# A change to a kernel

A Trainium2 kernel in Tile. Each change is traced through the code before it is run; then its result is given, and at the end why.

## The inputs

From the reference program:

~~~python
D_MODEL = 1024
BATCH = 1
SEQ = 1024
DEPTH = 1
CHUNK = 64
NORM_EPS = 1e-6
BRANCH_WIDTH = D_MODEL // 2
N_BRANCH = 3
GLA_HEADS = 4
GLA_DK = BRANCH_WIDTH // GLA_HEADS
GLA_DV = BRANCH_WIDTH // GLA_HEADS
GLA_RANK = 16
GLA_GATE_NORM = 16.0
S5_GROUP_CH = 16
S5_GROUPS = BRANCH_WIDTH // S5_GROUP_CH
S5_STATE = 64
S5_WIDTH = S5_GROUPS * S5_GROUP_CH
ML_HEADS = 4
ML_DH = BRANCH_WIDTH // ML_HEADS
ML_CONV = 4
D_FF = 2816
FFN_CONV = 3
GLA_QK = GLA_HEADS * GLA_DK
GLA_V = GLA_HEADS * GLA_DV
ML_W = ML_HEADS * ML_DH
IN_SPLITS = (GLA_QK, GLA_QK, GLA_V, GLA_RANK, GLA_V, S5_WIDTH,
             ML_W, ML_W, ML_W, ML_HEADS, ML_HEADS, ML_W, N_BRANCH * D_MODEL)
D_IN = sum(IN_SPLITS)
SPLIT_POINTS = tuple(int(v) for v in np.cumsum(IN_SPLITS)[:-1])
kernel_name = "hybrid_gla_s5_mlstm_convffn"
~~~

The reference program's inputs, by name, type and shape:

~~~text
x: float32 [1, 1024, 1024]
norm_mix_pre: float32 [1, 1024]
norm_mix_post: float32 [1, 1024]
norm_ffn_pre: float32 [1, 1024]
norm_ffn_post: float32 [1, 1024]
w_in: float32 [1, 1024, 7704]
gla_w_gk: float32 [1, 16, 512]
gla_b_gk: float32 [1, 512]
gla_norm: float32 [1, 128]
gla_w_proj: float32 [1, 512, 1024]
s5_a_re: float32 [1, 32, 64]
s5_a_im: float32 [1, 32, 64]
s5_log_dt: float32 [1, 32]
s5_b_re: float32 [1, 32, 64, 16]
s5_b_im: float32 [1, 32, 64, 16]
s5_c_re: float32 [1, 32, 16, 64]
s5_c_im: float32 [1, 32, 16, 64]
s5_d: float32 [1, 32, 16]
s5_w_glu: float32 [1, 512, 512]
s5_b_glu: float32 [1, 512]
s5_w_proj: float32 [1, 512, 1024]
ml_conv_w: float32 [1, 4, 1024]
ml_conv_b: float32 [1, 1024]
ml_b_i: float32 [1, 4]
ml_b_f: float32 [1, 4]
ml_w_proj: float32 [1, 512, 1024]
w_out: float32 [1, 1024, 1024]
ffn_w_up: float32 [1, 1024, 2816]
ffn_w_gate: float32 [1, 1024, 2816]
ffn_conv_w: float32 [1, 3, 2816]
ffn_conv_b: float32 [1, 2816]
ffn_w_down: float32 [1, 2816, 1024]
~~~

## The kernel

This version passes the check below. Parts that the changes do not touch are left out, as marked.

~~~python
import math
from contextlib import ExitStack
import concourse.bass as bass
import concourse.tile as tile
from concourse import mybir
from concourse._compat import with_exitstack
from concourse.masks import make_identity
F32 = mybir.dt.float32
F32R = mybir.dt.float32r
I32 = mybir.dt.int32
AF = mybir.ActivationFunctionType
ALU = mybir.AluOpType
AX = mybir.AxisListType
PSUM = bass.MemoryType.PSUM
DRAM = bass.MemoryType.DRAM
S = 1024
D = 1024
W = 512
RAW = 1
H = 4
DH = 128
# ... lines 22 to 25 left out
C_MQ, C_MK, C_MV, C_MI, C_MF, C_MO, C_G = 2576, 3088, 3600, 4112, 4116, 4120, 4632
@with_exitstack
def hybrid_layer(ctx: ExitStack, tc: tile.TileContext, a, out, dbg=None):
    nc = tc.nc
    pe, dve, act, pool, sync = nc.tensor, nc.vector, nc.scalar, nc.gpsimd, nc.sync
    const = ctx.enter_context(tc.tile_pool(name="const", bufs=1))
    wpool = ctx.enter_context(tc.tile_pool(name="w", bufs=2))
    small = ctx.enter_context(tc.tile_pool(name="small", bufs=4))
    ps2 = ctx.enter_context(tc.tile_pool(name="ps2", bufs=2, space=PSUM))
    ps1 = ctx.enter_context(tc.tile_pool(name="ps1", bufs=1, space=PSUM))
    dram = ctx.enter_context(tc.tile_pool(name="dram", bufs=1, space=DRAM))
    def big():
        return ps2.tile([128, 2, 512], F32, tag="z", name="z")
    def bank(shape):
        return ps1.tile(shape, F32, tag="m", name="m", bufs=3)
    wide = [False]
    def bank2(shape):
        if wide[0]:
            return bank(shape)
        return ps1.tile(shape, F32, tag="q", name="q", bufs=1)
# ... lines 46 to 50 left out
    act.activation(warm, neghalf, AF.Square)
    pow_ins = []
    def rstd_of(ssq, n, width):
        r = small.tile([128, n], F32, tag="rstd", name="rstd")
        pool.tensor_scalar(r, ssq, 1.0 / width, EPS, op0=ALU.mult, op1=ALU.add)
        pow_ins.append(pool.tensor_tensor(r, r, neghalf[:, 0:n], op=ALU.pow))
        return r
    def after(first, then):
        tc.add_manual_dep(then.ins, first.ins.name,
                          mybir.DependencyInfo(mybir.DependencyClass.NoSync, mybir.DependencyReason.DATA),
                          reason="order")
    chain = [False]
    tail = {}
    def ordered(eng, ins):
        if chain[0]:
            if eng in tail:
                after(tail[eng], ins)
# ... lines 68 to 75 stand in the diff
        for dst, src in srcs(raw):
            sync.dma_start(dst, src)
        if late is None:
            split(hi, lo, raw)
        else:
            late.append((hi, lo, raw))
        return hi, lo
# ... lines 83 to 91 left out
    def wide_tile(w, c0, n):
        return load_w(lambda raw: [(raw, w[:, c0:c0 + n].rearrange("(k p) c -> p k c", p=128))],
                      w.shape[0] // 128, n)
    def chan_major(wt, i, xh, xl, ps=None, ns=(0, 1)):
        hi, lo = wt
        nk = hi.shape[1]
        if ps is None:
            ps = big()
        c = slice(i * 128, (i + 1) * 128)
        for k in range(nk):
            for p, (l, r) in enumerate(((hi, xh), (hi, xl), (lo, xh))):
# ... lines 103 to 117 stand in the diff
    y_dram = [dram.tile([128, S], F32, name=f"y{j}") for j in range(4)]
    o_dram = [[dram.tile([128, S], F32, name=f"o{b}_{j}") for j in range(H)] for b in range(3)]
    x1_dram = [dram.tile([128, D], F32, name=f"x1_{i}") for i in range(8)]
    ustack, phase1 = ExitStack(), ExitStack()
    up = ustack.enter_context(tc.tile_pool(name="u", bufs=1, reuse_waits="tile"))
    uk = [tuple(up.tile([128, 4, S], F32R, name=f"u{kh}{q}") for q in "hl") for kh in range(2)]
    evp = phase1.enter_context(tc.tile_pool(name="ev", bufs=2))
    s5p = phase1.enter_context(tc.tile_pool(name="s5", bufs=1))
    mc = phase1.enter_context(tc.tile_pool(name="mc", bufs=1))
    gp = phase1.enter_context(tc.tile_pool(name="g", bufs=14))
    def g(shape, dt=F32):
        return gp.tile(shape, dt, tag="g", name="g")
    def q4(shape):
        return s5p.tile(shape, F32, tag="q4", name="q4", bufs=9)
# ... lines 132 to 136 left out
    def transpose_split(src, hi_of, lo_of, first=None):
        for hf in range(2):
            ps = bank([128, 4, 128])
            for k in range(4):
                ins = pe.transpose(ps[:, k, :], src[:, (hf * 4 + k) * 128:(hf * 4 + k + 1) * 128], ident)
                if first is not None:
                    after(first, ins)
            split(hi_of(hf), lo_of(hf), ps)
    def tok_mm(wt, i, lhs, put, c0, to=None):
        hi, lo = wt
        ps = big()[:, 0, 0:hi.shape[2]] if to is None else to([128, hi.shape[2]])
        for k in range(8):
# ... lines 149 to 155 stand in the diff
        def put(i, c0, ps):
            n = min(ps.shape[1], W - c0)
            t = evp.tile([128, n], F32, tag="ev", name="ev")
            ordered("act", act.copy(t, ps[:, 0:n]))
            sync.dma_start(dst[i, :, c0:c0 + n], t)
            if n < ps.shape[1]:
                ordered("act", act.copy(lif[:, i, :], ps[:, n:]))
        return put
    lif = mc.tile([128, 8, 24], F32, name="lif")
    VN = 268
    def load_x(i):
        xt = g([128, D])
        for hf in range(2):
            c = slice(hf * 512, (hf + 1) * 512)
# ... lines 170 to 175 left out
    for hf in range(2):
        c = slice(hf * 512, (hf + 1) * 512)
# ... lines 178 to 184 left out
    def norm(i):
        if 0 < i < 5:
            xts.append(load_x(i + 3))
        xn = g([128, D])
        ssq = small.tile([128, 1], F32, tag="ssq", name="ssq")
        ordered("act", act.activation(xn, xts[i], AF.Square, accum_out=ssq))
        r = rstd_of(ssq, 1, D)
        ordered("dve", dve.scalar_tensor_tensor(out=xn, in0=xts[i], scalar=r[:, 0:1], in1=gain,
                                                op0=ALU.mult, op1=ALU.mult))
        xns.append(xn)
    def chunks(w, ks):
        hi, lo, raw = w
        for k in ks:
            split(hi[:, k:k + 2, :], lo[:, k:k + 2, :], raw[:, k:k + 2, :])
# ... lines 199 to 201 left out
    for i in range(10):
        if i < 8:
            t = slice(i * 128, (i + 1) * 128)
            transpose_split(xns[i], lambda hf: uk[hf][0][:, :, t], lambda hf: uk[hf][1][:, :, t])
            if i == 0:
                chunks(late[0], (2, 4, 6))
                vw.append(load_w(lambda raw: [
# ... lines 209 to 214 left out
            tok_mm(vw[0], i, tok_lhs, put_dram(v_dram[0]), 0)
        if i >= 2:
            tok_mm(vw[1], i - 2, tok_lhs, put_dram(v_dram[0]), VN)
# ... lines 218 to 235 left out
    ps = bank([128, 64])
# ... lines 237 to 246 left out
    ps = bank([128, 88])
# ... lines 248 to 260 left out
    lrx = g([128, S], F32R)
    pool.memset(lrx.bitcast(F32), 0.0)
    for e in range(2):
        ps = bank([16, 4, 128])
        for q in range(4):
            pe.transpose(ps[:, q, :], lif[:, e * 4 + q, 0:16], ident)
        t = slice(e * 512, (e + 1) * 512)
        z = ps.rearrange("p a b -> p (a b)")
        act.copy(lrx[0:16, t], z)
        act.copy(lrx[64:80, t], z)
        dve.tensor_tensor(lrx[32:48, t], z, lrx[0:16, t].bitcast(F32), op=ALU.subtract)
    wgr = g([128, W])
    pool.memset(wgr, 0.0)
    for o in (0, 32, 64):
        sync.dma_start(wgr[o:o + 16, :], a["gla_w_gk"][0])
    wg = mc.tile([128, W], F32R, name="wg")
# ... lines 277 to 294 stand in the diff
        dve.tensor_tensor(mn.rearrange("p (c l) -> p c l", l=64),
                          b3[:, :, 63:64].to_broadcast([128, 16, 64]), b3, op=ALU.subtract)
        act.activation(ax, b, AF.Exp, scale=1.0 / 16)
        dec = small.tile([128, 16], F32, tag="dec", name="dec")
# ... lines 299 to 305 stand in the diff
        dve.scalar_tensor_tensor(out=t, in0=t, scalar=1.0, in1=flat(ps), op0=ALU.add, op1=ALU.mult)
        return t
    def gla_inner(h, E, r2):
# ... lines 309 to 314 stand in the diff
            for q in range(4):
# ... lines 316 to 328 stand in the diff
            for p in range(2):
                kv = bank([128, 4, 128])
                for q in range(4 - (o and p)):
# ... lines 332 to 334 left out
                if p == 0:
                    act.copy(st[o][:, 1::2, :], kv)
                else:
                    act.copy(st[o][:, 2::2, :], kv[:, 0:3, :])
                    if o == 0:
                        act.copy(st[1][:, 0, :], kv[:, 3, :])
            for c in range(o * 8, min(o * 8 + 8, 15)):
# ... lines 342 to 355 stand in the diff
            for q in range(4):
                for e in range(2):
                    c = (hf * 4 + q) * 2 + e
# ... lines 359 to 371 stand in the diff
                pe.transpose(po[:, q, :], os_[hf][:, 0, q, :], ident)
            t = slice(hf * 512, (hf + 1) * 512)
            dve.scalar_tensor_tensor(out=r2[0][:, t], in0=po.rearrange("p a b -> p (a b)"),
                                     scalar=half[:, 4:5], in1=r2[0][:, t], op0=ALU.mult, op1=ALU.mult)
        sync.dma_start(o_dram[0][h], r2[0])
# ... lines 377 to 386 left out
    kscale = 0.25 * DH ** -0.5
    def ml_gates():
# ... lines 389 to 399 left out
        for dst, b_, o in ((ig, bi, 16), (xf, bf, 20)):
            dve.tensor_tensor(dst.rearrange("p h j -> p j h"), lif[:, :, o:o + 4],
                              b_.unsqueeze(1).to_broadcast([128, 8, 4]), op=ALU.add)
        dve.scalar_tensor_tensor(out=e1, in0=xf, scalar=-1.0, in1=xf, op0=ALU.mult, op1=ALU.max)
        act.activation(e1, e1, AF.Exp, scale=-1.0)
# ... lines 405 to 411 stand in the diff
        dve.tensor_copy(f32c(bb), ps)
        dve.tensor_tensor(aa, ig, bb, op=ALU.subtract)
        ps = bank([1, 32])
# ... lines 415 to 428 stand in the diff
        dve.tensor_copy(f32c(cmr), ps)
        d0 = mt("d0", (1, 4, 8))
        pool.memset(d0[:, :, 0:1], -3.0e38)
        dve.tensor_copy(d0[:, :, 1:8], blr[:, :, 0:7])
        dve.tensor_scalar(cmr[:, :, 0:1], cmr[:, :, 0:1], 0.0, None, op0=ALU.max)
        mcr = mt("mcr", (1, 2, 4, 8))
# ... lines 435 to 441 stand in the diff
        dve.tensor_copy(mcol, ps)
        dve.tensor_scalar(ct, cm, mcol[:, 0:1], None, op0=ALU.max)
        sync.dma_start(c_dram, ct)
        ps = bank([128, 2, 32])
# ... lines 446 to 452 stand in the diff
        dve.tensor_copy(f32c(ctk), ps)
        dve.tensor_tensor(f32c(s_in), mb[:, 0, :], f32c(ctk), op=ALU.subtract)
        act.activation(s_in, s_in, AF.Exp)
        dve.tensor_tensor(enm, bb, ctk, op=ALU.add)
        act.activation(enm, enm, AF.Exp, scale=-1.0)
        dve.tensor_tensor(f32c(kwx), f32c(aa), mb[:, 1, :], op=ALU.subtract)
        act.activation(kwx, kwx, AF.Exp)
        dve.tensor_scalar(kwx, kwx, kscale, None, op0=ALU.mult)
        dve.tensor_tensor(f32c(scx), mb[:, 0, :], mb[:, 1, :], op=ALU.subtract)
        act.activation(scx, scx, AF.Exp)
    def conv_silu2(ps, j):
        z = flat(ps)
        acc, t = g([128, S]), g([128, S])
        act.activation(acc, z, AF.Identity, scale=cols[:, 24 + j:25 + j], bias=cols[:, 32 + j:33 + j])
# ... lines 467 to 473 left out
    def ml_weights(h):
        wm = g([128, 8, 128])
        sync.dma_start(wm, c_dram[h * 8:(h + 1) * 8, :].unsqueeze(0).broadcast_to([128, 8, 128]))
        for j in range(8):
            act.activation(wm[:, j, :], wm[:, j, :], AF.Exp, scale=-1.0, bias=aa[:, h, j:j + 1])
        pool.affine_select(wm, wm, pattern=[[0, 8], [1, 128]], compare_op=ALU.is_ge, fill=0.0,
                           base=0, channel_multiplier=-1)
        return wm
    def ml_inner(h, wm, qm, km, tm):
        vx = g([128, 8, 129])
        pool.memset(vx[:, :, 128:129], 1.0)
        sync.dma_start(vx[:, :, 0:128], v_dram[1][:, :, h * 128:(h + 1) * 128].rearrange("i p e -> p i e"))
        kw = g([128, 8, 128])
        for e in range(2):
            ps = bank([128, 4, 128])
            for q in range(4):
                j = e * 4 + q
# ... lines 491 to 496 stand in the diff
                t = slice((e * 4 + q) * 128, (e * 4 + q + 1) * 128)
# ... lines 498 to 504 stand in the diff
            kv = bank([128, 3, 129])
            for j in range(j0, j0 + n):
                pe.matmul(kv[:, j - j0, :], kw[:, j, :], vx[:, j, :], start=True, stop=True)
            act.copy(st[:, j0 + 1:j0 + 1 + n, :], kv[:, 0:n, :])
# ... lines 509 to 515 stand in the diff
            for q in range(n):
                j = j0 + q
                pe.matmul(pb[:, q, :], qm[:, j * 128:(j + 1) * 128], st[:, j, :], start=True, stop=True)
                pe.matmul(pa[:, q, :], wm[:, j, :], vx[:, j, :], start=True, stop=True)
            dst = nn[:, j0:j0 + n, :]
# ... lines 521 to 526 stand in the diff
        dve.tensor_tensor(rd, rd, enm[:, h, :], op=ALU.max)
        dve.tensor_scalar(rd, rd, 2.0, None, op0=ALU.mult)
# ... lines 529 to 535 stand in the diff
                pe.transpose(po[:, q, :], hd[:, e * 4 + q, :], ident)
            t = slice(e * 512, (e + 1) * 512)
            dve.scalar_tensor_tensor(out=tm[0][:, t], in0=tm[0][:, t], scalar=1.0,
                                     in1=po.rearrange("p a b -> p (a b)"), op0=ALU.add, op1=ALU.mult)
        sync.dma_start(o_dram[2][h], tm[0])
    def mul(o, x, y):
        pool.tensor_tensor(o, x, y, op=ALU.mult)
    def add(o, x, y):
        pool.tensor_tensor(o, x, y, op=ALU.add)
    def sub(o, x, y):
        pool.tensor_tensor(o, x, y, op=ALU.subtract)
    ptab = s5p.tile([128, 18, 32], F32, name="ptab")
    gtab = s5p.tile([128, 16, 32], F32, name="gtab")
    pr_t, pi_t = ptab[:, 0:9, :], ptab[:, 9:18, :]
    g_r, g_i = gtab[:, 0:8, :], gtab[:, 8:16, :]
    r8, t_hi, t_lo = (s5p.tile([128, 32], F32, name=n) for n in ("r8", "t_hi", "t_lo"))
    drow = s5p.tile([16, 32], F32, name="drow")
    iob = s5p.tile([128, 1, 128], F32, name="iob")
    magic = 1.5 * 2.0 ** 23
    def s5_base():
# ... lines 556 to 558 left out
        tm = q4([128, 16, 32])
        ldt, th, kk, mg, sn, cs, t1, zr, den, fr, fi, a_re, a_im = (tm[:, i, :] for i in range(13))
# ... lines 561 to 566 left out
        ps = bank2([128, 2, 32])
# ... lines 568 to 570 left out
        after(tail["dve"], dve.tensor_copy(tm[:, 11:13, :], ps))
        after(tail["act"], act.activation(ldt, ldt, AF.Exp))
        after(last_a, pool.tensor_tensor(mg, ldt, a_re, op=ALU.mult))
# ... lines 574 to 622 left out
        while n < 8:
            fb = [128, n, 32]
            cmul(pr_t[:, n + 1:2 * n + 1, :], pi_t[:, n + 1:2 * n + 1, :],
                 pr_t[:, 1:n + 1, :], pi_t[:, 1:n + 1, :],
                 pr_t[:, n:n + 1, :].to_broadcast(fb), pi_t[:, n:n + 1, :].to_broadcast(fb), n)
            n *= 2
        fb = [128, 8, 32]
        cmul(g_r, g_i, pr_t[:, 0:8, :], pi_t[:, 0:8, :], fr.unsqueeze(1).to_broadcast(fb),
             fi.unsqueeze(1).to_broadcast(fb), 8)
        pool.tensor_scalar(g_i, g_i, sgn[:, 0:1], -1.0, op0=ALU.mult, op1=ALU.mult)
    def s5_set(s):
        gs = slice(s * 4, s * 4 + 4)
        full = [128, 4, 8, 16]
        sq_ = [128, 4, 128]
        c0 = (s % 2) * 64
        def over_j(t):
            return t.unsqueeze(2).to_broadcast(full)
        def over_h(t):
            return t.rearrange("p n g -> p g n").unsqueeze(3).to_broadcast(full)
        bst = s5p.tile([128, 2, 4, 16], F32, tag="bst", name="bst", bufs=1)
        for i, nm, p0 in ((0, "s5_b_re", 0), (0, "s5_b_im", 64), (1, "s5_b_im", 0), (1, "s5_b_re", 64)):
            sync.dma_start(bst[p0:p0 + 64, i], a[nm][0, gs].rearrange("g p h -> p g h"))
        cl = s5p.tile([64, 3, 64], F32, tag="cl", name="cl", bufs=1)
# ... lines 646 to 649 left out
        ba, tmp = q4(full), q4(full)
        pool.tensor_tensor(ba, over_j(bst[:, 0]), over_h(g_r[:, :, gs]), op=ALU.mult)
        pool.tensor_tensor(tmp, over_j(bst[:, 1]), over_h(g_i[:, :, gs]), op=ALU.mult)
# ... lines 653 to 658 stand in the diff
        c01 = s5p.tile([128, 2, 4, 16], F32, tag="c01", name="c01", bufs=1)
        dve.tensor_scalar(c01[:, 0].rearrange("p g h -> p (g h)"), ps[:, 0, :], sgn[:, 0:1], None, op0=ALU.mult)
        dve.tensor_scalar(c01[:, 1].rearrange("p g h -> p (g h)"), ps[:, 1, :], -1.0, None, op0=ALU.mult)
        ca, tmp = q4(full), q4(full)
# ... lines 663 to 669 stand in the diff
            pe.transpose(ps[:, q, :], ba[:, q].rearrange("p j h -> p (j h)"), ident)
        act.copy(bv, ps)
        ps = bank2(sq_)
# ... lines 673 to 678 stand in the diff
        for q in range(4):
            pe.matmul(ps[:, q, 0:16], ba[:, q, 0, :], c01[:, 0, q, :], start=True, stop=True)
            pe.matmul(ps[:, q, 16:128], ba[:, q, 0, :],
                      ca[:, q, 0:7, :].rearrange("p n h -> p (n h)"), start=True, stop=True)
        act.copy(kt[:, :, 7:15, :], ps.rearrange("p q (n h) -> p q n h", h=16))
        dd = s5p.tile([16, 4, 16], F32, tag="dd", name="dd", bufs=1)
        pool.tensor_tensor(dd, ident[0:16, 0:16].unsqueeze(1).to_broadcast([16, 4, 16]),
                           drow[:, gs].unsqueeze(2).to_broadcast([16, 4, 16]), op=ALU.mult)
        pool.tensor_tensor(kt[:, :, 7, :], kt[:, :, 7, :], dd, op=ALU.add)
        tt = q4(sq_)
        for j in range(8):
            sync.dma_start(tt[j * 16:(j + 1) * 16], kt[:, :, j:j + 8, :].rearrange("p q n h -> p q (n h)"))
        ph, pl, pk = q4(sq_), q4(sq_), q4(sq_)
        mul(ph, iob.to_broadcast(sq_), t_hi[:, gs].unsqueeze(2).to_broadcast(sq_))
        mul(pl, iob.to_broadcast(sq_), t_lo[:, gs].unsqueeze(2).to_broadcast(sq_))
# ... lines 694 to 698 left out
                add(ph, ph, pl)
        sn, cs = pl, pk
        act.activation(sn, ph, AF.Sin, scale=sgnpi[:, 0:1])
# ... lines 702 to 708 stand in the diff
            pe.matmul(ps[:, q, :], bv[:, q, :], ut[:, q, :], start=True, stop=True)
        act.copy(vv, ps)
        act.copy(ww[0:64], ps[64:128])
        act.copy(ww[64:128], ps[0:64])
        w1, w2, t1, xx = q4(sq_), q4(sq_), q4(sq_), q4([128, 4, 129])
# ... lines 714 to 721 left out
        vtt(w2, w2, t1, ALU.subtract)
        for w, o in ((w1, vv), (w2, ww)):
            for q in range(4):
                dve.tensor_tensor_scan(o[:, q, :], r8[:, s * 4 + q:s * 4 + q + 1].to_broadcast([128, 128]),
                                       w[:, q, :], 0.0, op0=ALU.mult, op1=ALU.add)
# ... lines 727 to 734 stand in the diff
        dst = ys[:, :, c0:c0 + 64].rearrange("p j (g h) -> p g j h", h=16)
        ps = bank2(sq_)
        for q in range(4):
            pe.matmul(ps[:, q, :], ut[:, q, :], tt[:, q, :], start=True, stop=True)
        act.copy(dst, ps.rearrange("p q (j h) -> p q j h", h=16))
        ps = bank2(sq_)
        for q in range(4):
            pe.matmul(ps[:, q, :], xx[:, q, 0:128], ca[:, q].rearrange("p n h -> p (n h)"),
                      start=True, stop=True)
# ... lines 744 to 750 stand in the diff
                pe.transpose(ps[:, q, :], ys[:, e * 4 + q, :], ident)
            yt = q4(sq_)
            act.activation(yt, ps, AF.Gelu_apprx_tanh)
            sync.dma_start(y_dram[s // 2][:, e * 512:(e + 1) * 512], yt.rearrange("p a b -> p (a b)"))
# ... lines 755 to 848 stand in the diff
    def flush():
        while pend:
            pend.pop(0)()
# ... lines 852 to 855 left out
    def strassen(stack, base, spare):
        tpl = stack.enter_context(tc.tile_pool(name="st", bufs=1, reuse_waits="tile"))
        xp = stack.enter_context(tc.tile_pool(name="sx", bufs=1, reuse_waits="tile"))
        tp = stack.enter_context(tc.tile_pool(name="sc", bufs=2, reuse_waits="tile"))
        ut = [tuple(tpl.tile([128, 4, 512], F32R, name=f"t{i}{q}") for q in "hl") for i in range(4)]
        def combos(k):
            e = xp.tile([128, 3, 512], F32, tag="xh", name="xh")
            d = xp.tile([128, 3, 512], F32, tag="xl", name="xl")
            def whole(dst, kh, n):
                hi, lo = base(kh, n)
                dve.tensor_tensor(dst, f32v(hi)[:, k, :], f32v(lo)[:, k, :], op=ALU.add)
# ... lines 867 to 870 left out
            dve.tensor_tensor(d[:, 0], e[:, 2], e[:, 1], op=ALU.subtract)
            dve.tensor_tensor(e[:, 1], e[:, 1], e[:, 0], op=ALU.subtract)
            dve.tensor_tensor(e[:, 0], d[:, 0], e[:, 0], op=ALU.add)
            dve.tensor_tensor(d[:, 1], d[:, 1], e[:, 0], op=ALU.subtract)
            for i, src in enumerate((e[:, 1], e[:, 0], d[:, 0], d[:, 1])):
                split(ut[i][0][:, k, :], ut[i][1][:, k, :], src)
        def prep(raw, swap):
            ah = wpool.tile([128, 4, 512], F32R, tag="hi", name="hi")
# ... lines 879 to 885 left out
            for i, src in ((0, a11), (1, a12), (2, a22)):
                split(ah[:, i], al[:, i], src)
            pool.tensor_tensor(a22, a21, a22, op=ALU.add)
            pool.tensor_tensor(a21, a11, a21, op=ALU.subtract)
            pool.tensor_tensor(a11, a22, a11, op=ALU.subtract)
            pool.tensor_tensor(a12, a12, a11, op=ALU.subtract)
            split(ah[:, 3], al[:, 3], a11)
            for i, src in ((0, a22), (1, a21), (2, a12)):
                split(bh[:, i], bl[:, i], src)
            return (ah, al), (bh, bl)
        def prod(ps, w, i, b):
            (hi, lo), (bh, bl) = w, b
            for k in range(4):
                c = slice(k * 128, (k + 1) * 128)
                for p, (l, r) in enumerate(((hi, bh), (hi, bl), (lo, bh))):
# ... lines 901 to 904 left out
        def run(w):
            wa, wb = w
            za, zb = big(), big()
# ... lines 908 to 911 left out
            act.copy(g0, p1)
            plus(u0, g0, p2)
            p6, p5 = prod(zb[:, 0, :], wa, 3, ut[1]), prod(zb[:, 1, :], wb, 0, ut[0])
            mark = plus(g0, g0, p6)
            plus(u1, g0, p5)
            plus(g0, g0, prod(bank([128, 512]), wb, 1, ut[2]))
            mark2 = plus(g1, g0, p5)
            mark3 = plus(u1, u1, prod(bank([128, 512]), wb, 2, base(1, 1)))
            plus(g0, g0, prod(bank([128, 512]), wa, 2, ut[3]))
            return u, gt, (mark, mark3), mark2
        return combos, prep, run, tp
    def gate_raw(b, jj):
        c0 = C_G + b * D + jj * 256
        raw = wpool.tile([128, 2, 8, 128], F32, tag="raw", name="raw", bufs=RAW)
        for i in range(2):
            sync.dma_start(raw[:, i], w_in[:, c0 + i * 128:c0 + (i + 1) * 128].rearrange("(k p) c -> p k c", p=128))
        return raw
    def prep_std(raw):
        hi = wpool.tile([128, 2, 8, 128], F32R, tag="hi", name="hi")
        lo = wpool.tile([128, 2, 8, 128], F32R, tag="lo", name="lo")
        for i in range(2):
            split(hi[:, i], lo[:, i], raw[:, i])
        return hi, lo
    def std(w, e, ns=(0, 1), ps=None):
        return chan_major((w[0][:, e], w[1][:, e]), 0, xs[0], xs[1], ps, ns)
    def put_gate(dst, t, src):
# ... lines 938 to 955 stand in the diff
    phase1.close()
    gstack = ExitStack()
    def u_base(kh, n):
# ... lines 959 to 961 left out
    while gpairs:
        b, jj = gpairs.pop(0)
        raw = gate_raw(*gpairs[0]) if gpairs else None
        if isinstance(w[0], tuple):
            nw = prep(raw, False) if gpairs else None
            u, gt, _, last_add = run(w)
            srcs = dsts = (u, gt)
        else:
# ... lines 970 to 973 left out
            srcs = [flat(std(w, e)) for e in range(2)]
# ... lines 975 to 981 left out
    kp = ctx.enter_context(tc.tile_pool(name="k", bufs=1, reuse_waits="tile"))
    op = pstack.enter_context(tc.tile_pool(name="o", bufs=8, reuse_waits="tile"))
    op2 = pstack.enter_context(tc.tile_pool(name="o2", bufs=4, reuse_waits="tile"))
    ohl = [pstack.enter_context(tc.tile_pool(name=f"oh{i}", bufs=8, reuse_waits="tile")) for i in range(3)]
    mg = pstack.enter_context(tc.tile_pool(name="mg", bufs=1, reuse_waits="tile"))
    def halves(j, src, sc, where, first=False):
        th_, tl = (ohl[where].tile([128, S], F32R, tag="ohl", name="ohl") for _ in range(2))
        ins = ordered("act", act.mul(th_, src, sc))
        if first:
            after(ins, last_tanh)
        ins = ordered("dve", dve.scalar_tensor_tensor(out=tl, in0=src, scalar=sc, in1=th_.bitcast(F32),
                                                      op0=ALU.mult, op1=ALU.subtract))
        if first:
            after(ins, last_add)
        return th_, tl
    def staged(src, eng=sync):
        t = op.tile([128, S], F32, tag="or", name="or", bufs=4)
        eng.dma_start(t, src)
        return t
    def load_o(srcs, where, eng=sync):
        ts = [staged(src, eng) for src in srcs]
        return [halves(j, ts[j], 1.0, where, eng is pool and j < 2) for j in range(H)]
    def half_of(xs_, q):
        return lambda k, n: xs_[k][q][:, n * 512:(n + 1) * 512]
    def glu(ys):
        ws = wide_tile(a["s5_w_glu"][0], 0, 512)
        outs = []
        for j in range(4):
            ps = chan_major(ws, j, half_of(ys, 0), half_of(ys, 1))
            t = op2.tile([128, S], F32, tag="pt", name="pt")
            act.activation(t, flat(ps), AF.Tanh, scale=0.5, bias=half[:, j:j + 1])
            y = staged(y_dram[j])
            o = op.tile([128, S], F32, tag="or", name="or", bufs=4)
# ... lines 1015 to 1017 left out
            outs.append(o)
        return [halves(j, outs[j], 0.5, 2) for j in range(4)]
    wo, parts = {}, {}
    def load_wo(nh, kh, where=wpool, stage=None):
        raws = []
        for k in range(0, 4, 2):
# ... lines 1024 to 1026 left out
            elif k == 0:
                both = wpool.tile([128, 4, 512], F32, tag="raw", name="raw", bufs=RAW)
# ... lines 1029 to 1033 left out
            raws.append(raw)
        hi, lo = (where.tile([128, 4, 512], F32R, **(dict(tag=q, name=q) if where is wpool else dict(name=f"wo{q}{kh}")))
                  for q in ("hi", "lo"))
        parts[nh, kh] = [split(hi[:, k, :], lo[:, k, :], raws[k // 2][:, k % 2, :]) for k in range(4)]
        wo[nh, kh] = (hi, lo)
# ... lines 1039 to 1041 left out
    def project(b, os_):
# ... lines 1043 to 1046 left out
        for j in range(8):
# ... lines 1048 to 1053 left out
            ps = chan_major(ws, j % 4, half_of(os_, 0), half_of(os_, 1))
            dst = merged[j] if b == 0 else t
            dve.scalar_tensor_tensor(out=dst, in0=t, scalar=1.0, in1=flat(ps), op0=ALU.add, op1=ALU.mult)
# ... lines 1057 to 1065 left out
    tail.clear()
    chain[0] = True
    ys = load_o(y_dram, 0, pool)
    chain[0] = False
    o0 = load_o(o_dram[0], 1)
    o1 = glu(ys)
# ... lines 1072 to 1077 left out
    u2p = ffn1.enter_context(tc.tile_pool(name="u2", bufs=1, reuse_waits="tile"))
    ub = {(kh, n): tuple(u2p.tile([128, 4, 512], F32R, name=f"u2{kh}{n}{q}") for q in "hl")
          for kh in range(2) for n in range(2)}
    with tc.tile_pool(name="dt", bufs=2, reuse_waits="tile") as dt, tc.tile_pool(name="dx", bufs=2, reuse_waits="tile") as dx, tc.tile_pool(name="dy", bufs=2, reuse_waits="tile") as dy, tc.tile_pool(name="wo", bufs=1, reuse_waits="tile") as wop:
        ms = {}
        def load_m(i):
            mr = dt.tile([128, 6, 128], F32, tag="mr", name="mr")
            mh, ml = (dt.tile([128, 8, 128], F32R, tag=q, name=q) for q in ("mh", "ml"))
            ms[i] = mh, ml, big()
            sync.dma_start(mr, m_dram[i])
            return split_m(i, slice(0, 6), mr)
        def split_m(i, ks, src):
            mh, ml, _ = ms[i]
            return (act.mul(mh[:, ks, :], src, 0.5),
                    dve.scalar_tensor_tensor(out=ml[:, ks, :], in0=src, scalar=0.5,
                                             in1=mh[:, ks, :].bitcast(F32), op0=ALU.mult, op1=ALU.subtract))
        def split_last(i):
            return split_m(i, slice(6, 8), m67[:, :, i * 128:(i + 1) * 128])
        def out_mm(i, nh, ks):
            mh, ml, ps = ms[i]
            for k in ks:
                hi, lo = wo[nh, k // 4]
                for p, (l, r) in enumerate(((mh, hi), (ml, hi), (mh, lo))):
                    ins = pe.matmul(ps[:, nh, :], l[:, k, :], r[:, k % 4, :],
                                    start=(k == 0 and p == 0), stop=(k == 7 and p == 2))
            return ins
# ... lines 1104 to 1115 left out
        for ins in parts[1, 0]:
            for e in range(2):
                after(m_ins[1][e], ins[e])
# ... lines 1119 to 1122 left out
        for i in range(8):
            ts = slice(i * 128, (i + 1) * 128)
            if i < 2:
                out_mm(i, 0, (6, 7))
            else:
# ... lines 1128 to 1130 left out
                pend.pop(0)(half_done)
# ... lines 1132 to 1136 left out
            ssq = small.tile([128, 1], F32, tag="ssq", name="ssq")
            act.activation(x1, flat(ps), AF.Square, accum_out=ssq)
            r = rstd_of(ssq, 1, D)
            dve.scalar_tensor_tensor(out=x1, in0=flat(ps), scalar=r[:, 0:1], in1=gpost, op0=ALU.mult, op1=ALU.mult)
            dve.tensor_tensor(x1, x1, xr, op=ALU.add)
            sync.dma_start(x1_dram[i], x1)
            def post(first=None, x1=x1, xr=xr, ts=ts):
                ssq = small.tile([128, 1], F32, tag="ssq", name="ssq")
                act.activation(xr, x1, AF.Square, accum_out=ssq)
                r = rstd_of(ssq, 1, D)
                dve.scalar_tensor_tensor(out=xr, in0=x1, scalar=r[:, 0:1], in1=gpre, op0=ALU.mult, op1=ALU.mult)
                n, c = ts.start // 512, slice(ts.start % 512, ts.start % 512 + 128)
                transpose_split(xr, lambda hf: ub[hf, n][0][:, :, c],
                                lambda hf: ub[hf, n][1][:, :, c], first)
            pend.append(post)
# ... lines 1152 to 1161 left out
    def f_raw(f):
        fc = slice(f * 128, (f + 1) * 128)
        raw = wpool.tile([128, 2, 8, 128], F32, tag="raw", name="raw", bufs=RAW)
# ... lines 1165 to 1167 left out
    def conv(f, src):
        cv = cvs[f % 2]
        first = act.activation(cv, src, AF.Identity, scale=fcol[:, 44 + f:45 + f], bias=fcol[:, 66 + f:67 + f])
        for k in (1, 2):
            ins = dve.scalar_tensor_tensor(out=cv[:, k:], in0=src[:, 0:S - k],
# ... lines 1173 to 1187 left out
    for f in range(NF):
# ... lines 1189 to 1197 left out
        else:
            u, gt, mark, _ = run(w)
# ... lines 1200 to 1207 left out
    dp = ctx.enter_context(tc.tile_pool(name="dn", bufs=1, reuse_waits="tile"))
    dm = ctx.enter_context(tc.tile_pool(name="dm", bufs=1, reuse_waits="tile"))
    groups = ((0, 2), (2, 2), (4, 1), (5, 2), (7, 2), (9, 2))
    NG = len(groups)
    def block(name, of=dp):
        return [of.tile([128, n, 512], F32, name=f"{name}{k}") for k, n in groups]
    bx, a11, a12, by, a21 = (block(n) for n in ("bx", "aa", "ab", "by", "ac"))
# ... lines 1215 to 1268 left out
    def prep_step(s):
# ... lines 1270 to 1273 left out
        hi = wpool.tile([128, 4, 512], F32R, tag="hi", name="hi")
# ... lines 1275 to 1286 left out
    def down_mm(ps, hi, lo, n, t, first=False, last=False):
# ... lines 1288 to 1296 left out
    def weigh(src, ssq, c, dst=None):
        act.activation(scr, src, AF.Square, accum_out=ssq[:, c:c + 1])
# ... lines 1299 to 1301 left out
    def weigh_first(src, ssq, c):
        ins = weigh(src, ssq, c)
        pool.tensor_scalar(ssq[:, c:c + 1], ssq[:, c:c + 1], 1.0 / D, EPS, op0=ALU.mult, op1=ALU.add)
        return ins
    def finish(half_, t, parts):
        ssq = ssqs[half_][t]
        new = 1 - half_
        r = small.tile([128, 1], F32, tag="ssq", name="rfin")
# ... lines 1310 to 1312 left out
        def rest():
            for c in (new, half_):
                src, x1 = parts[c], x1b[t][:, c, :]
# ... lines 1316 to 1398 left out
def kernel(**inputs):
# ... lines 1400 to 1411 left out
    for i, (shape, dtype) in enumerate(_OUTS):
        dt = _mybir.dt.from_np(_np.dtype(dtype))
        outs.append(nc.dram_tensor(f"out_{i}_dram", shape, dt, kind="ExternalOutput").ap())
# ... lines 1415 to 1418 left out
~~~

## The check

Each version is built for the chip and then run in the instruction-level simulator with its race detector on. The run must end, and the outputs must be finite and agree with the reference within bounds. A version can fail by a data race, a semaphore race, a deadlock, NaN or inf, wrong values, a read of memory that it has not written, or a refusal by the build. The simulator fills memory that was never written with NaN and refuses most reads of bytes that still belong to an earlier tile. Tile gives a tile its slot at its first write; tiles of one tag take their slots in the order in which the code first writes them, while other ready work may be reordered; a deadlock over slots is found when the kernel is built.

## Change 1, to the kernel above

~~~diff
--- before.py
+++ after.py
@@ -68,8 +68,10 @@
             tail[eng] = ins
         return ins
     def split(hi, lo, src):
-        return (ordered("act", act.copy(hi, src)),
+        made = (ordered("act", act.copy(hi, src)),
                 ordered("dve", dve.tensor_tensor(lo, src, hi.bitcast(F32), op=ALU.subtract)))
+        free_.update(i.ins.name for i in made)
+        return made
     def load_w(srcs, rows, cols, late=None, keep=None):
         raw = wpool.tile([128, rows, cols], F32, tag="raw", name="raw", bufs=RAW)
         hi, lo = keep or [wpool.tile([128, rows, cols], F32R, tag=q, name=q) for q in ("hi", "lo")]
@@ -103,15 +105,51 @@
                 for n in ns:
                     pe.matmul(ps[:, n, :], l[:, k, c], r(k, n),
                               start=(k == 0 and p == 0), stop=(k == nk - 1 and p == 2))
-            if k == 3 and midway:
-                midway[0]()
+            tick(6 * len(ns) * 0.114)
         return ps
-    midway = []
+    now, turns, seen, newest, free_ = [0.0], [], [0], {}, set()
+    def note(first=None):
+        traced = nc.cur_bb.bb.instructions
+        bound, work = set(), 0.0
+        for ins in traced[seen[0]:]:
+            e = ins.engine
+            if e == mybir.EngineType.PE:
+                work += 0.13
+            if e not in (mybir.EngineType.PE, mybir.EngineType.DVE):
+                continue
+            if first is not None and e not in bound and e in newest:
+                bound.add(e)
+                tc.add_manual_dep(ins, newest[e],
+                                  mybir.DependencyInfo(mybir.DependencyClass.NoSync, mybir.DependencyReason.DATA),
+                                  reason="turn")
+            if ins.name not in free_:
+                newest[e] = ins.name
+        seen[0] = len(traced)
+        return work
+    def resume(turn_):
+        note()
+        try:
+            wait = next(turn_[1])
+        except StopIteration:
+            turns.remove(turn_)
+            wait = 0.0
+        now[0] += note(turn_)
+        turn_[0] = now[0] + wait
+    def spawn(gen, wait=0.0):
+        turns.append([now[0] + wait, gen])
+        return turns[-1]
+    def tick(us):
+        now[0] += us
+        due = [t for t in turns if t[0] <= now[0]]
+        if due:
+            resume(min(due, key=lambda t: t[0]))
+    def finish_turn(turn_):
+        while any(t is turn_ for t in turns):
+            resume(turn_)
     def flat(ps):
         return ps.rearrange("p a b -> p (a b)")
     GSTD = 2
     MVB = 0
-    RATE = 0.6
     v_dram = [dram.tile([8, 128, W], F32, name=f"v{b}") for b in range(2)]
     su_dram = dram.tile([8, 128, W], F32, name="su")
     su_rows = su_dram.rearrange("i p c -> (i p) c").rearrange("(b j) c -> b j c", j=8)
@@ -149,7 +187,10 @@
             for p, (l, r) in enumerate(((0, hi), (1, hi), (0, lo))):
                 pe.matmul(ps, lhs(l, k, i), r[:, k, :],
                           start=(k == 0 and p == 0), stop=(k == 7 and p == 2))
+            if k == 3:
+                tick(1.45)
         put(i, c0, ps)
+        tick(1.45)
     def tok_lhs(l, k, i):
         return uk[k // 4][l][:, k % 4, i * 128:(i + 1) * 128]
     def put_dram(dst):
@@ -277,18 +318,18 @@
     wgl = g([128, W], F32R)
     split(wg, wgl, wgr)
     dve.tensor_copy(wg[64:96, :], wgl[64:96, :].bitcast(F32))
-    def gla_gates(h):
-        ps = big()
-        for n in range(2):
-            pe.matmul(ps[:, n, :], wg[:, h * 128:(h + 1) * 128], lrx[:, n * 512:(n + 1) * 512],
-                      start=True, stop=True)
-        z = flat(ps)
+    def gla_gates(h, E):
         bias = cols[:, 40 + h:41 + h]
         ax, mn, b = g([128, S]), g([128, S]), g([128, S])
-        dve.tensor_scalar(mn, z, bias, 0.0, op0=ALU.add, op1=ALU.min)
-        dve.scalar_tensor_tensor(out=ax, in0=mn, scalar=2.0, in1=z, op0=ALU.mult, op1=ALU.subtract)
+        for n in range(2):
+            t = slice(n * 512, (n + 1) * 512)
+            z = bank([128, 512])
+            pe.matmul(z, wg[:, h * 128:(h + 1) * 128], lrx[:, t], start=True, stop=True)
+            dve.tensor_scalar(mn[:, t], z, bias, 0.0, op0=ALU.add, op1=ALU.min)
+            dve.scalar_tensor_tensor(out=ax[:, t], in0=mn[:, t], scalar=2.0, in1=z, op0=ALU.mult, op1=ALU.subtract)
         act.activation(ax, ax, AF.Exp, bias=ngk[:, h:h + 1])
         act.activation(ax, ax, AF.Ln, bias=1.0)
+        yield 8.0
         dve.tensor_tensor(mn, mn, ax, op=ALU.subtract)
         dve.tensor_tensor_scan(b, cmask, mn, 0.0, op0=ALU.mult, op1=ALU.add)
         b3 = b.rearrange("p (c l) -> p c l", l=64)
@@ -299,7 +340,7 @@
         act.copy(dec, ax[:, 63::64])
         act.activation(b, b, AF.Exp, scale=-1.0 / 16)
         act.activation(mn, mn, AF.Exp, scale=1.0 / 16)
-        return ax, b, mn, dec
+        E[:] = ax, b, mn, dec
     def silu2(ps):
         t = g([128, S])
         act.activation(t, flat(ps), AF.Tanh, scale=0.5)
@@ -309,6 +350,7 @@
         qd, ki, kd, dec = E
         vt = g([128, 8, 128])
         sync.dma_start(vt, v_dram[0][:, :, h * 128:(h + 1) * 128].rearrange("i p e -> p i e"))
+        yield 1.0
         kt = g([128, 8, 128])
         for hf in range(2):
             ps = bank([128, 4, 128])
@@ -316,13 +358,14 @@
                 pr = hf * 4 + q
                 pe.transpose(ps[:, q, :], kd[:, pr * 128:(pr + 1) * 128], ident)
             act.copy(kt[:, hf * 4:hf * 4 + 4, :], ps)
+        yield 3.0
         for hf in range(2):
             ps = bank([128, 4, 128])
             for q in range(4):
                 t = slice((hf * 4 + q) * 128, (hf * 4 + q + 1) * 128)
                 pe.matmul(ps[:, q, :], ki[:, t], qd[:, t], start=True, stop=True)
             dve.copy_predicated(scz_t[:, hf], imask.to_broadcast([128, 4, 128]), ps)
-        yield
+        yield 1.5
         st = [g([128, 8, 128]) for _ in range(2)]
         pool.memset(st[0][:, 0, :], 0.0)
         for o in range(2):
@@ -342,14 +385,15 @@
                 to = st[(c + 1) // 8][:, (c + 1) % 8, :]
                 dve.scalar_tensor_tensor(out=to, in0=st[c // 8][:, c % 8, :], scalar=dec[:, c:c + 1],
                                          in1=to, op0=ALU.mult, op1=ALU.add)
+            yield 1.0
         os_ = [g([128, 2, 4, 128]) for _ in range(2)]
         for hf in range(2):
             pa = bank([128, 4, 128])
             for q in range(4):
                 pe.matmul(pa[:, q, :], scz_t[:, hf, q, :], vt[:, hf * 4 + q, :], start=True, stop=True)
             act.copy(os_[hf][:, 0], pa)
-        yield
-        yield
+        yield 10.0
+        sums = []
         for hf in range(2):
             oo, sq = os_[hf][:, 0], os_[hf][:, 1]
             pb = bank([128, 4, 128])
@@ -359,13 +403,19 @@
                     pe.matmul(pb[e * 64:(e + 1) * 64, q, :], qd[:, c * 64:(c + 1) * 64],
                               st[c // 8][:, c % 8, :], start=True, stop=True)
             dve.tensor_tensor(oo, oo, pb, op=ALU.add)
-            pool.tensor_tensor(sq, oo, oo, op=ALU.mult)
+            act.activation(sq, oo, AF.Square)
+        yield 2.5
+        for hf in range(2):
             ssq = small.tile([128, 4], F32, tag="ssq4", name="ssq4")
-            dve.tensor_reduce(ssq, sq, axis=AX.X, op=ALU.add)
-            rs = rstd_of(ssq, 4, DH)
-            dve.tensor_tensor(oo, oo, rs.unsqueeze(2).to_broadcast([128, 4, 128]), op=ALU.mult)
-        yield
-        yield
+            dve.tensor_reduce(ssq, os_[hf][:, 1], axis=AX.X, op=ALU.add)
+            sums.append(rstd_of(ssq, 4, DH))
+        yield 6.0
+        for hf in range(2):
+            oo = os_[hf][:, 0]
+            dve.tensor_tensor(oo, oo, sums[hf].unsqueeze(2).to_broadcast([128, 4, 128]), op=ALU.mult)
+        yield 3.0
+        while r2[0] is None:
+            yield 1.0
         for hf in range(2):
             po = bank([128, 4, 128])
             for q in range(4):
@@ -405,7 +455,7 @@
         act.activation(e1, e1, AF.Ln, bias=1.0)
         dve.tensor_scalar(lf, xf, 0.0, None, op0=ALU.min)
         dve.tensor_tensor(lf, lf, e1, op=ALU.subtract)
-        yield
+        yield 5.0
         ps = bank([128, 32])
         pe.matmul(ps, triu, f32c(lf), start=True, stop=True)
         bb = mt("bb")
@@ -415,14 +465,14 @@
         pe.matmul(ps, ones[:, 0:1], f32c(lf), start=True, stop=True)
         blr = mt("blr", (1, 4, 8))
         dve.tensor_copy(f32c(blr), ps)
-        yield
+        yield 5.0
         ps = bank([32, 128])
         pe.transpose(ps, f32c(aa), ident)
         rowt = mt("rowt", (32, 3, 128))
         at, cm, ct = rowt[:, 0, :], rowt[:, 1, :], rowt[:, 2, :]
         dve.tensor_copy(at, ps)
         dve.tensor_tensor_scan(cm, ones[0:32, :], at, -3.0e38, op0=ALU.mult, op1=ALU.max)
-        yield
+        yield 5.0
         ps = bank([1, 32])
         pe.matmul(ps, cm[:, 127:128], ident[0:32, 0:32], start=True, stop=True)
         cmr = mt("cmr", (1, 4, 8))
@@ -435,7 +485,7 @@
         dve.tensor_tensor_scan(f32c(mcr[:, 1]), f32c(d0), f32c(cmr), 0.0, op0=ALU.add, op1=ALU.max)
         pool.memset(mcr[:, 0, :, 0:1], 0.0)
         dve.tensor_tensor(mcr[:, 0, :, 1:8], mcr[:, 1, :, 0:7], blr[:, :, 0:7], op=ALU.add)
-        yield
+        yield 5.0
         ps = bank([32, 1])
         pe.matmul(ps, f32c(mcr[:, 0]), ones[0:1, 0:1], start=True, stop=True)
         mcol = mt("mcol", (32, 1))
@@ -446,7 +496,7 @@
         pe.matmul(ps, ones[0:1, :], mcr.rearrange("p a h j -> p (a h j)"), start=True, stop=True)
         mb = mt("mb", (128, 2, 32))
         dve.tensor_copy(mb, ps)
-        yield
+        yield 5.0
         ps = bank([128, 32])
         pe.transpose(ps, ct, ident[0:32, 0:32])
         ctk = mt("ctk")
@@ -491,6 +541,7 @@
                 pe.transpose(ps[:, q, :], km[:, j * 128:(j + 1) * 128], ident)
             dve.tensor_tensor(kw[:, e * 4:e * 4 + 4, :], ps,
                               kwx[:, h, e * 4:e * 4 + 4].unsqueeze(2).to_broadcast([128, 4, 128]), op=ALU.mult)
+        yield 1.5
         for e in range(2):
             ps = bank([128, 4, 128])
             for q in range(4):
@@ -498,7 +549,7 @@
                 pe.matmul(ps[:, q, :], km[:, t], qm[:, t], start=True, stop=True)
             dve.scalar_tensor_tensor(out=wm[:, e * 4:e * 4 + 4, :], in0=ps, scalar=kscale,
                                      in1=wm[:, e * 4:e * 4 + 4, :], op0=ALU.mult, op1=ALU.mult)
-        yield
+        yield 1.5
         st = g([128, 8, 129])
         pool.memset(st[:, 0, :], 0.0)
         for j0, n in ((0, 3), (3, 3), (6, 1)):
@@ -509,7 +560,7 @@
             for j in range(j0, j0 + n):
                 dve.scalar_tensor_tensor(out=st[:, j + 1, :], in0=st[:, j, :], scalar=scx[:, h, j:j + 1],
                                          in1=st[:, j + 1, :], op0=ALU.mult, op1=ALU.add)
-        yield
+        yield 5.0
         nn = g([128, 8, 129])
         for j0, n in ((0, 3), (3, 3), (6, 2)):
             pa, pb = bank([128, 3, 129]), bank([128, 3, 129])
@@ -521,6 +572,8 @@
             dve.tensor_tensor(dst, pb[:, 0:n, :],
                               s_in[:, h, j0:j0 + n].unsqueeze(2).to_broadcast([128, n, 129]), op=ALU.mult)
             dve.tensor_tensor(dst, dst, pa[:, 0:n, :], op=ALU.add)
+            if n == 3:
+                yield 1.5
         rd = small.tile([128, 8], F32, tag="rd", name="rd")
         dve.scalar_tensor_tensor(out=rd, in0=nn[:, :, 128], scalar=-1.0, in1=nn[:, :, 128],
                                  op0=ALU.mult, op1=ALU.max)
@@ -529,7 +582,7 @@
         dve.reciprocal(rd, rd)
         hd = g([128, 8, 128])
         dve.tensor_tensor(hd, nn[:, :, 0:128], rd.unsqueeze(2).to_broadcast([128, 8, 128]), op=ALU.mult)
-        yield
+        yield 7.0
         for e in range(2):
             po = bank([128, 4, 128])
             for q in range(4):
@@ -653,6 +706,7 @@
         pool.tensor_tensor(ba, ba, tmp, op=ALU.add)
         zr_ = q4(full)
         pool.tensor_copy(zr_, zt.rearrange("p j (g h) -> p g j h", h=16)[:, :, ::-1, :])
+        yield 6.0
         ps = bank2([128, 2, 64])
         for i in range(2):
             pe.transpose(ps[:, i, :], cl[:, i:i + 2, :].rearrange("p a b -> p (a b)"), ident[0:64, 0:64])
@@ -663,7 +717,7 @@
         pool.tensor_tensor(ca, over_j(c01[:, 0]), over_h(pr_t[:, 1:9, gs]), op=ALU.mult)
         pool.tensor_tensor(tmp, over_j(c01[:, 1]), over_h(pi_t[:, 1:9, gs]), op=ALU.mult)
         pool.tensor_tensor(ca, ca, tmp, op=ALU.add)
-        yield
+        yield 7.0
         bv, ut = q4(sq_), q4(sq_)
         ps = bank2(sq_)
         for q in range(4):
@@ -673,6 +727,7 @@
         for q in range(4):
             pe.transpose(ps[:, q, :], zr_[:, q].rearrange("p j h -> p (j h)"), ident)
         act.copy(ut, ps)
+        yield 2.0
         kt = s5p.tile([16, 4, 15, 16], F32, tag="kt", name="kt", bufs=1)
         pool.memset(kt[:, :, 0:7, :], 0.0)
         ps = bank2([16, 4, 128])
@@ -702,7 +757,7 @@
         act.activation(cs, ph, AF.Sin, scale=math.pi)
         mul(cs, cs, cs)
         dve.tensor_scalar(cs, cs, -2.0, 1.0, op0=ALU.mult, op1=ALU.add)
-        yield
+        yield 8.0
         vv, ww = q4(sq_), q4(sq_)
         ps = bank2(sq_)
         for q in range(4):
@@ -727,8 +782,7 @@
         vtt(t1, ww, sn, ALU.mult)
         vtt(w1, vv, cs, ALU.mult)
         vtt(xx[:, :, 1:129], w1, t1, ALU.subtract)
-        yield
-        yield
+        yield 16.0
         if s % 2 == 0:
             ysp.append(s5p.tile([128, 8, 128], F32, tag="ys", name="ys", bufs=1))
         ys = ysp[-1]
@@ -744,7 +798,7 @@
         dve.tensor_tensor(dst, dst, ps.rearrange("p q (j h) -> p q j h", h=16), op=ALU.add)
         if s % 2 == 0:
             return
-        yield
+        yield 4.0
         for e in range(2):
             ps = bank2(sq_)
             for q in range(4):
@@ -755,94 +809,64 @@
     ysp = []
     def s5_all():
         s5_base()
-        yield
+        yield 20.0
         for s in range(8):
             while s // 4 not in su_done:
-                yield
+                yield 2.0
             yield from s5_set(s)
-            yield
-    running = []
-    credit = [0.0]
-    def advance():
-        step([gen for gen in running])
-    def extra():
-        credit[0] += RATE
-        if credit[0] >= 1.0 and s5 in running:
-            credit[0] -= 1.0
-            step([s5])
-    def step(gens):
-        for gen in gens:
-            try:
-                next(gen)
-            except StopIteration:
-                running.remove(gen)
-    def pump(n):
-        for _ in range(n):
-            advance()
-    def su_half(hf, mid=None):
+            yield 0.5
+    def su_half(hf):
         wt = wide_tile(w_in, C_SU + hf * 256, 256)
         for i in range(8):
             tok_mm(wt, i, tok_lhs, put_dram(su_dram), hf * 256, bank)
-            if i % 4 == 3:
-                advance()
-            if i == 1 and mid:
-                mid()
+            if i == 1 and hf == 0:
+                gates.append(spawn(gla_gates(0, E)))
+                spawn(ml_gates(), 10.0)
         su_done.append(hf)
     nxt = []
     su_done = []
-    s5 = None
-    gates0 = []
-    su_half(0, lambda: gates0.append(gla_gates(0)))
-    E = gates0[0]
-    running.append(ml_gates())
-    s5 = s5_all()
-    running.append(s5)
+    gates = []
+    E = []
+    spawn(s5_all())
+    su_half(0)
     su_half(1)
-    midway.append(extra)
     for h in range(H):
         wt = nxt.pop(0) if nxt else col_tiles(w_in, [C_K + h * 128, C_Q + h * 128])
         pk = flat(chan_major(wt, 0, u_hi, u_lo))
-        advance()
+        finish_turn(gates.pop(0))
         dve.tensor_tensor(E[1], pk, E[1], op=ALU.mult)
         dve.tensor_tensor(E[2], pk, E[2], op=ALU.mult)
         pq = flat(chan_major(wt, 1, u_hi, u_lo))
-        advance()
         dve.scalar_tensor_tensor(out=E[0], in0=pq, scalar=DH ** -0.5, in1=E[0], op0=ALU.mult, op1=ALU.mult)
         r2 = [None]
-        running.append(gla_inner(h, E, r2))
+        spawn(gla_inner(h, E, r2))
         if h % 2 == 0:
             rw = col_tiles(w_in, [C_R + h * 128, C_R + (h + 1) * 128])
         if h + 1 < H:
             nxt.append(col_tiles(w_in, [C_K + (h + 1) * 128, C_Q + (h + 1) * 128]))
-        E = gla_gates(h + 1) if h + 1 < H else None
+            E = []
+            gates.append(spawn(gla_gates(h + 1, E), 6.0))
         ps = chan_major(rw, h % 2, u_hi, u_lo)
-        advance()
         r2[0] = silu2(ps)
     for hf in range(2):
         wt = wide_tile(w_in, C_MV + hf * 256, 256)
         for i in range(8):
-            tok_mm(wt, i, tok_lhs, put_dram(v_dram[1]), hf * 256, None)
-            if i % 4 == 3:
-                advance()
+            tok_mm(wt, i, tok_lhs, put_dram(v_dram[1]), hf * 256, bank if hf == i == 0 else None)
     for h in range(H):
         wt = nxt.pop(0) if nxt else col_tiles(w_in, [C_MK + h * 128, C_MQ + h * 128])
         wm = ml_weights(h)
         ps = chan_major(wt, 0, u_hi, u_lo)
-        advance()
         km = conv_silu2(ps, 4 + h)
         ps = chan_major(wt, 1, u_hi, u_lo)
-        advance()
         qm = conv_silu2(ps, h)
         if h % 2 == 0:
             ow = col_tiles(w_in, [C_MO + h * 128, C_MO + (h + 1) * 128])
         if h + 1 < H:
             nxt.append(col_tiles(w_in, [C_MK + (h + 1) * 128, C_MQ + (h + 1) * 128]))
         ps = chan_major(ow, h % 2, u_hi, u_lo)
-        advance()
         tm = g([128, S])
         act.activation(tm, flat(ps), AF.Tanh, scale=0.5)
-        last = ml_inner(h, wm, qm, km, [tm])
-        running.append(last)
+        spawn(ml_inner(h, wm, qm, km, [tm]))
     m_dram = dram.tile([8, 128, 6, 128], F32, name="m")
     gate_dram = [[dram.tile([128, S], F32, name=f"gate{b}{j}") for j in range(8)] for b in range(3)]
     pend = []
@@ -938,18 +962,16 @@
         ins = act.activation(t, src, AF.Tanh, scale=0.5)
         sync.dma_start(dst, t)
         return ins
-    midway.clear()
     xs = (u_hi, u_lo)
     order = (0, 2, 1)
     gpairs = [(b, jj) for b in order for jj in range(4)]
     wide[0] = True
     w = prep_std(gate_raw(*gpairs[0]))
-    while running:
+    while turns:
         b, jj = gpairs.pop(0)
         nw = prep_std(gate_raw(*gpairs[0]))
         for e in range(2):
             ps = flat(std(w, e))
-            pump(2)
             put_gate(gate_dram[b][jj * 2 + e], g([128, S]), ps)
         w = nw
     wide[0] = False
~~~

### Trace

1. Hunks in order.
- `split` records the names of its two instructions in `free_`.
- `chan_major` calls `tick` after each k; `midway` gives way to `now/turns/seen/newest`, `note`, `resume`, `spawn`, `tick`, `finish_turn`.
- `tok_mm` ticks at k == 3 (accumulation open) and after `put`.
- `gla_gates` becomes a generator on two `bank` tiles (tag m, 3 slots) instead of one `big` (tag z), and fills `E[:]`.
- `gla_inner`: timed yields, Square moved to ScalarE, two `rstd` tiles kept over yields, a wait for `r2[0]`.
- `ml_gates`, `ml_inner`, `s5_set`, `s5_all`: timed and extra yields.
- Driver: `running`, `pump`, `advance`, `extra` removed; spawns added; the first `v_dram[1]` tile uses `bank`; gate loop runs `while turns`.

2. Names. `split` reads `free_`, bound further down in `hybrid_layer`. The printed calls of `split` and `load_w` all come after that binding. `ordered` returns `ins`, so `i.ins.name` exists. `su_half` reads `gates` and `E`, and both are assigned before `su_half(0)`. `su_done = []` precedes the first tick that can resume `s5_all`. Left-out lines might still name `midway` or `running`; the printed ones do not.

3. Does a resumed turn re-enter `tick`? Only `chan_major` and `tok_mm` call it, and the printed generator bodies call neither. No "generator already executing" arises. `turns.remove(turn_)` compares lists `[time, gen]`; generators compare by identity, so the right one goes.

4. `E` for head 0: spawned at i == 1 of `su_half(0)`. `finish_turn(gates.pop(0))` drains it before `E[1]` is read. There is one spawn in `su_half` (hf == 0 only) and three for h = 0, 1, 2, against four pops. `E = []` rebinds the name, but the running `gla_inner(h, E, r2)` already holds its own list. `E[0]`, `E[1]`, `E[2]` are scaled before `spawn(gla_inner…)`, so its first reads come after those writes in trace order.

5. Numbers in `gla_gates`: `bank([128, 512])` F32 is 2 KiB, one bank, and one matmul of 512 columns fits it. `mn[:, t]` and `ax[:, t]` for n = 0, 1 cover 0:1024, so Exp over `ax` reads only written bytes. Each VectorE op takes one PSUM input (`z`) and one SBUF input at most, which is legal.

6. Can the m tag (3 slots) deadlock when `tok_mm` holds a bank at k == 3? It holds one. The turns due there are `gla_gates(0)`, `ml_gates`, s5 and, in the V phase at hf = i = 0, `gla_inner`. Each printed segment consumes its bank before the next yield. `gla_gates` makes two in sequence; `kv`, `pa`, `pb` and `po` are each evacuated in their segment. One held plus at most two new gives 3. `ml_inner` opens `pa` and `pb` together, but main then uses `big`, or the new `if n == 3: yield` falls after both are read. s5 uses tag q until `wide`, and then main holds only z. Closed.

7. The open accumulation group. Could a turn's `start=True` clear its bits? The Trainium skill's PSUM page says first_mm clears a whole bank on the written quadrants. Two live tiles never share a bank under Tile, so the group in its own bank is safe. `chan_major` also ticks with its z banks open, and the turns no longer use z. This is why the gates moved to `bank`: with z they would compete with the open product.

8. `scz_t` is one buffer for all heads. Could head h+1 write it before head h reads it? Each head gives 3 products × 8 ticks = 24 ticks of 6·2·0.114 = 1.37 us. For head h: first segment at tick 1, transposes at 2, scores (write) at about 5, states at about 7 and 8, `pa` (read) at about 9. Add a few ticks for contention with s5 and the gates. Head h+1's write falls at about tick 29. The read is traced first, so the later write waits for it. Closed.

9. Slots of g (14). `pb` of head h comes at about tick 9 + 8 = 17, perhaps 22 with contention, before head h+1 spawns at 24. From then head h keeps `os_` ×2 and r2, 3 tiles. Head h+1 at its states: qd, vt, kt, st ×2 = 5; the gates of h+2: 3; lrx and `scz_t`: 2. That is 13. At `pa`: qd, vt, st ×2, os_ ×2 = 6, r2 1, gates 3, lrx and `scz_t` 2 = 12. It fits, with little margin. Whether left-out code holds another g tile is not visible.

10. ML phase: wm, qm, tm, vx, st, nn = 6 at the peak, plus the next wm, km, acc and t = 10. `ml_inner` waits add up to about 18 us against 33 us of main work per head, so it rarely meets the next. Below 14.

11. Small tags. `rstd` has 4 slots and `gla_inner` now keeps 2 over `yield 6.0`. Two heads overlapping there would need exactly 4, and by step 8 they do not overlap there. `ssq4` is consumed within its segment. `dec`: at most about three live of 4.

12. `AF.Square` writes `os_[hf][:, 1]` from `os_[hf][:, 0]`, both SBUF, [128,4,128]. The reduce after the yield reads those bytes and the later multiply reads `sums[hf]`. Same arithmetic. `while r2[0] is None` ends, because main assigns `r2[0]` 8 ticks after the spawn and later ticks resume the turn.

13. Does `ml_gates` end before `ml_weights(0)`, with no `finish_turn` on it? It starts 10 us after i == 1 and has waits of 5 us, six in all, about 40 to 60 us. Main traces over 130 us in the GLA heads and 46 us in the V tiles first. `aa` and `c_dram` are written before they are read.

14. s5 may now begin inside `su_half(0)`. `s5_base` shows no read of `su_dram`; set 0 waits for `su_done`, appended after all eight `put`s. Set s uses 64 channels, so four sets per half of 256 agrees with `s // 4`. q4 tiles are made by this one generator in unchanged order.

15. Does the gate loop exhaust `gpairs`? s5 needs about 20 + 8·50 = 420 us. Main up to the gates gives 46 + 131 + 46 + 131 = 354 us plus about 100 of turn work counted by `note`. A few passes of at least 22 us suffice; 12 pairs are available. `turns` is empty at `phase1.close()`.

16. `note`'s edges: `add_manual_dep(ins, newest[e], …)` has the same argument order as `after`, later instruction first. `newest[e]` was traced earlier on the same engine, so every edge points backward and no cycle forms. Data waits remain Tile's.

17. Weighing: no fault is met. The riskiest access is the reuse of `scz_t` and g slots under clock-driven interleaving; the 24-tick head period against `pa` near tick 9 and `pb` near 17 closes it. The residual risk is a slot deadlock from an unseen g tile, or a builder refusal around the raw instruction list. The forecast is a pass.

Verdict before the run: it passes the check (chance of passing: 80 in 100).

### Result

The version deadlocked.

~~~text
DeadlockException: Deadlock detected!
Tile q4_5251 (needed by I-5255, InstTensorTensor from kernel.py::771) is waiting for a slot of tag 'q4' (without tag= or offset=, a tile's tag is its name) of pool 's5' (bufs=9); all of that tag's slots are held by q4_5041, q4_5101, q4_5156, q4_5166, q4_5167, q4_5239, q4_5240, q4_5249, q4_5252.
Tile z_5567 (needed by I-5568, InstMatmult from kernel.py::106) is waiting for a slot of tag 'z' (without tag= or offset=, a tile's tag is its name) of pool 'ps2' (bufs=2); all of that tag's slots are held by z_5340, z_5465.
Tile raw_5854 (needed by I-5855, InstDMACopy from kernel.py::951) is waiting for a slot of tag 'raw' (without tag= or offset=, a tile's tag is its name) of pool 'w' (bufs=1); all of that tag's slots are held by raw_5705.
Tile hi_5744 (needed by I-5746, InstTensorCopy from kernel.py::71) is waiting for a slot of tag 'hi' (without tag= or offset=, a tile's tag is its name) of pool 'w' (bufs=2); all of that tag's slots are held by hi_5334, hi_5561.
If the tiles on a line above must be live at the same time, raise bufs= for their tag or give some of them another tag.
  line 1437, in kernel: with _tile.TileContext(nc) as tc:
~~~

## Trying a fix

In `s5_set`, `q4_5251` is `t1`. The nine q4 slots hold `ca`, `ut`, `tt`, `sn`, `cs`, `vv`, `ww`, `w1`, `xx` (5041 to 5252), and `w2` has none yet. `ut` and `tt` end only at the matmuls after `yield 16.0`. Before change 1 those could be scheduled ahead of the blocked DVE work. Now `note` ties a turn's first PE and DVE instruction to `newest`, which may belong to another turn. Likely `ml_inner` waits behind blocked s5 DVE work, its unwritten g and m tiles hold back later ones, and z, hi and raw follow. One repair is to end `ut` and `tt` before `t1`'s write in trace order. Moving their product ahead of `w1` does so, leaving nine live, without dropping edges or assuming space for larger bufs.

~~~diff
--- before.py
+++ after.py
@@ -766,4 +766,12 @@
         act.copy(ww[0:64], ps[64:128])
         act.copy(ww[64:128], ps[0:64])
+        if s % 2 == 0:
+            ysp.append(s5p.tile([128, 8, 128], F32, tag="ys", name="ys", bufs=1))
+        ys = ysp[-1]
+        dst = ys[:, :, c0:c0 + 64].rearrange("p j (g h) -> p g j h", h=16)
+        ps = bank2(sq_)
+        for q in range(4):
+            pe.matmul(ps[:, q, :], ut[:, q, :], tt[:, q, :], start=True, stop=True)
+        act.copy(dst, ps.rearrange("p q (j h) -> p q j h", h=16))
         w1, w2, t1, xx = q4(sq_), q4(sq_), q4(sq_), q4([128, 4, 129])
         pool.memset(xx[:, :, 0:1], 0.0)
@@ -784,12 +792,4 @@
         vtt(xx[:, :, 1:129], w1, t1, ALU.subtract)
         yield 16.0
-        if s % 2 == 0:
-            ysp.append(s5p.tile([128, 8, 128], F32, tag="ys", name="ys", bufs=1))
-        ys = ysp[-1]
-        dst = ys[:, :, c0:c0 + 64].rearrange("p j (g h) -> p g j h", h=16)
-        ps = bank2(sq_)
-        for q in range(4):
-            pe.matmul(ps[:, q, :], ut[:, q, :], tt[:, q, :], start=True, stop=True)
-        act.copy(dst, ps.rearrange("p q (j h) -> p q j h", h=16))
         ps = bank2(sq_)
         for q in range(4):
~~~

After the move `ut` and `tt` have their last use before `w1` is written, so `ca`, `sn`, `cs`, `vv`, `ww`, `w1`, `w2`, `t1` and `xx` fill exactly nine slots, and no later turn is needed to free one. The extra PSUM tile follows the copies out of the first, and `ys` is last read by earlier code. The remaining risk is a similar reliance in left-out lines or a g shortage; a pass is more likely than not. Chance of passing: 77 in 100.

The patched version passed the check.

The pass bears out that ending `ut` and `tt` earlier removes the deadlock; the patched version was not run on a chip. It does not test the likely return path through `ml_inner`, which rests partly on left-out lines. The patch cures the fault and leaves the code of `note` as it is. The try says "without dropping edges", which is not exact: the `ut`/`tt` product is no longer the first PE instruction of a resumed turn, so it loses the `note` edge that it had, and the `xx` product becomes the first one after `yield 16.0`. The pass therefore does not tell the earlier place in the trace from the loss of that edge. It gives up spacing: the `ut`/`tt` product joins the turn of the `vv` product, and only the `xx` product stays after `yield 16.0`.

## Why change 1 failed

Tile's release rule decides the case: a slot is free only after the last accessor of its tile. A first write that needs the slot therefore waits for that accessor, wherever it stands in the trace.

In the first kernel no edge held the product of `ut` and `tt` behind other turns. It could be scheduled while the vector work waited for a slot, and that protected the tag although eleven tiles are live in trace order.

On a chip. The build stops while the instructions are being ordered, so no program exists and nothing reaches a chip.

On a chip. The build stops while the instructions are being ordered, so no program exists and nothing reaches a chip.

The trace in hindsight. Step 14 stopped too early: "q4 tiles are made by this one generator in unchanged order." Order was checked, but the live count against `bufs=9` was not. Eleven tiles from `ca` to `xx` are live in trace order, two too many.

Step 16 tested the new edges only against each other: "every edge points backward and no cycle forms". Slot waits also form edges, and a backward program-order edge can hold back the instruction that frees a slot. The printed `yield 16.0` before that product, with `note` binding the turn's first PE instruction, showed this.

Step 6 counted only banks, steps 9 and 10 only `g`, and step 11 only the small tags, so no step counted the live q4 tiles. Step 13 says "six in all"; the diff prints five `yield 5.0` in `ml_gates`, which does not alter its finding. Step 17 named a slot deadlock but blamed an unseen g tile. The patched version passed with the code of `note` unchanged, so turn edges can stay where the trace order fits the slots.

To carry over. When a change adds ordering edges, count each tag's live tiles in trace order against `bufs`. If the count exceeds it, find the instruction whose early scheduling freed the slots and check whether the new edges hold it back.
